# A change to a kernel

A Trainium2 kernel in Tile for eight cores. Each change is traced through the code before it is run; then its result is given, and at the end why.

## The inputs

From the reference program:

~~~python
D_MODEL = 1024
BATCH = 1
SEQ = 1024
DEPTH = 1
HEAD_DIM = 64
N_Q_HEADS = 8
N_KV_HEADS = 2
Q_PER_KV = N_Q_HEADS // N_KV_HEADS
ATTN_WIDTH = N_Q_HEADS * HEAD_DIM
KV_WIDTH = N_KV_HEADS * HEAD_DIM
WINDOW = 128
ATTN_BLOCK = WINDOW
CONV_WIDTH = D_MODEL // 2
CONV_KERNEL = 31
MIX_WIDTH = ATTN_WIDTH + CONV_WIDTH
IN_WIDTH = ATTN_WIDTH + 2 * KV_WIDTH + 2 * CONV_WIDTH
N_EXPERTS = 32
TOP_K = 4
D_EXPERT = D_MODEL
SWIGLU_LIMIT = 7.0
SWIGLU_ALPHA = 1.702
EXPERT_BLOCK = 128
RMS_EPS = 1e-5
LN_EPS = 1e-5
kernel_name = "hymba_conformer_swa_sink_moe"
_drawn_inputs = setup_float32
def setup_float32(seed: int = 0) -> dict:
    key = jax.random.key(0)
    ks = jax.random.split(key, 24)
    f32 = jnp.float32
    def nrm(k, shape, scale):
        return jax.random.normal(k, shape, f32) * scale
    L = DEPTH
    return {
        "x": nrm(ks[0], (BATCH, SEQ, D_MODEL), 1.0),
        "g_mix": 1.0 + nrm(ks[1], (L, D_MODEL), 0.02),
        "w_in": nrm(ks[2], (L, D_MODEL, IN_WIDTH), D_MODEL ** -0.5),
        "b_in": nrm(ks[3], (L, IN_WIDTH), 0.02),
        "sinks": nrm(ks[4], (L, N_Q_HEADS), 0.5),
        "w_dw": nrm(ks[5], (L, CONV_KERNEL, CONV_WIDTH), CONV_KERNEL ** -0.5),
        "b_dw": nrm(ks[6], (L, CONV_WIDTH), 0.02),
        "ln_g": 1.0 + nrm(ks[7], (L, CONV_WIDTH), 0.02),
        "ln_b": nrm(ks[8], (L, CONV_WIDTH), 0.02),
        "g_attn_out": 1.0 + nrm(ks[9], (L, ATTN_WIDTH), 0.02),
        "g_conv_out": 1.0 + nrm(ks[10], (L, CONV_WIDTH), 0.02),
        "w_out": nrm(ks[11], (L, MIX_WIDTH, D_MODEL), MIX_WIDTH ** -0.5),
        "b_out": nrm(ks[12], (L, D_MODEL), 0.02),
        "g_ffn": 1.0 + nrm(ks[13], (L, D_MODEL), 0.02),
        "w_router": nrm(ks[14], (L, D_MODEL, N_EXPERTS), D_MODEL ** -0.5),
        "b_router": nrm(ks[15], (L, N_EXPERTS), 0.01),
        "w1": nrm(ks[16], (L, N_EXPERTS, D_MODEL, 2 * D_EXPERT), D_MODEL ** -0.5),
        "b1": nrm(ks[17], (L, N_EXPERTS, 2 * D_EXPERT), 0.02),
        "w2": nrm(ks[18], (L, N_EXPERTS, D_EXPERT, D_MODEL), D_EXPERT ** -0.5),
        "b2": nrm(ks[19], (L, N_EXPERTS, D_MODEL), 0.02),
        "g_final": 1.0 + nrm(ks[20], (D_MODEL,), 0.02),
    }
def setup_float32(seed=0):
    import zlib
    import numpy as np
    out = dict(_drawn_inputs(seed))
    spreads = {}
    factors = {'sinks': 4.76, 'b_router': 2.713, 'b1': 6.849, 'b2': 7.955, 'g_final': 2.95}
    for name, (base, spread) in spreads.items():
        noise = np.random.default_rng([zlib.crc32(name.encode()), seed]).standard_normal(out[name].shape)
        drawn = base * np.exp(spread * noise) if base else spread * noise
        out[name] = __import__('jax').numpy.asarray(drawn.astype(out[name].dtype))
    for name, factor in factors.items():
        out[name] = (out[name] * factor).astype(out[name].dtype)
    return out
def setup_inputs():
    return {k: jnp.asarray(v).astype(jnp.bfloat16) for k, v in setup_float32(0).items()}
~~~

## The kernel

This version passes the check below. Parts that the changes do not touch are left out, as marked.

~~~python
# ... lines 1 to 6 stand in the diff
ALU = mybir.AluOpType
AX = mybir.AxisListType
SH = ("core_a", "core_b", "hbm")
# ... lines 10 to 15 stand in the diff
        "b1": (None, SH, None),
        "w2": (None, SH, None, None),
    }
def kernel(tc, ins, outs):
    nc = tc.nc
    V, S, T, P = nc.vector, nc.scalar, nc.tensor, nc.gpsimd
# ... lines 22 to 28 stand in the diff
    mk = np.zeros((8, 128, 272), np.float32)
    mk[:, :, :128] = np.where(ii[None, :] > ii[:, None], 0.0, NEG)[None]
    mk[:, :, 128:256] = np.where(ii[None, :] <= ii[:, None], 0.0, NEG)[None]
    mk[0, :, :128] = NEG
    mk[1:, :, 256] = 1.0
    mask_t = nc.inline_tensor(mk.reshape(1024, 272).astype(bfnp), name="mask_t")
    tid_t = nc.inline_tensor((ii[:, None] + 128 * np.arange(8)[None, :]).astype(np.float32), name="tid_t")
    pid = nc.sync.partition_id()
    from contextlib import ExitStack
    with ExitStack() as stk:
        keep = stk.enter_context(tc.tile_pool(name="keep", bufs=1))
        dpool = stk.enter_context(tc.tile_pool(name="dram", bufs=1, space=DRAM))
        wpool = stk.enter_context(tc.tile_pool(name="wp", bufs=1))
        h_all = dpool.tile([1024, 1024], bf, name="h_all")
        part = [dpool.tile([1152, 512], bf, name=f"part{i}") for i in range(2)]
        identf = keep.tile([128, 161], f32, name="identf")
        mhalf = keep.tile([128, 1], f32, name="mhalf")
        ident = keep.tile([128, 128], bf, name="ident")
        x_mid = keep.tile([128, 1024], f32, name="x_mid")
        gfinB = keep.tile([128, 1024], bf, name="gfinB")
        b1T = keep.tile([128, 2, 32], f32, name="b1T")
        b2s = keep.tile([32, 1024], bf, name="b2s")
        GT = keep.tile([32, 128], f16, name="GT")
        cnt_i = keep.tile([128, 8], i32, name="cnt_i")
# ... lines 53 to 62 stand in the diff
            r = pool.tile([128, 1], f32, name="rs_r", tag="rs_r", bufs=8)
            P.tensor_tensor(r[:], v[:], mhalf[:], op=ALU.pow)
            if post != 1.0:
                V.tensor_scalar(r[:], r[:], post, None, op0=ALU.mult)
            return r
        def after(d, other, why):
            tc.add_manual_dep(d.ins, other.ins.name,
                              mybir.DependencyInfo(mybir.DependencyClass.Sync, mybir.DependencyReason.DATA), reason=why)
        wchunks = []
        prev = []
        extra = []
        gatekeeper = []
        def load_chunk():
# ... lines 76 to 82 stand in the diff
            if c < 4:
                src = ins["w1"][0, e].rearrange("(k p) f -> p k f", p=128)[:, :, c * 512:(c + 1) * 512]
            else:
                src = ins["w2"][0, e].rearrange("(k p) f -> p k f", p=128)[:, :, (c - 4) * 512:(c - 3) * 512]
            for h in range(2):
                d = nc.sync.dma_start(out=t[:, 4 * h:4 * h + 4, :], in_=src[:, 4 * h:4 * h + 4, :])
                if len(prev) >= 3:
                    after(d, prev[-3], "keep the DMA queue short")
                if gatekeeper:
                    after(d, gatekeeper[0], "let the routing exchange go first")
                prev.append(d)
            wchunks.append(t)
        with ExitStack() as sa:
            A = sa.enter_context(tc.tile_pool(name="A", bufs=1))
            psA = sa.enter_context(tc.tile_pool(name="psA", bufs=1, space=PSUM))
# ... lines 98 to 108 stand in the diff
            rows = A.tile([1, 4864], bf, name="rows")
            wr = A.tile([128, 8, 32], bf, name="wr")
            b1r = A.tile([32, 256], bf, name="b1r")
# ... lines 112 to 121 stand in the diff
            for nme, src in (("b_v", ins["b_in"][0:1, 640:768]), ("sinks", ins["sinks"][0:1, :]),
                             ("b_dw", ins["b_dw"][0:1, :]), ("ln_g", ins["ln_g"][0:1, :]), ("ln_b", ins["ln_b"][0:1, :]),
                             ("b_out", ins["b_out"][0:1, :]), ("g_ffn", ins["g_ffn"][0:1, :]),
                             ("b_router", ins["b_router"][0:1, :]), ("g_final", ins["g_final"][:].unsqueeze(0))):
                n = src.shape[1]
                offs[nme] = (o, o + n)
                rowsrc.append((rows[0:1, o:o + n], src))
                o += n
            P.dma_start(out=wd[:], in_=ins["w_dw"][0])
# ... lines 131 to 143 stand in the diff
                d = nc.sync.dma_start(out=w_in[:, :, a:b], in_=w_in_r[:, :, a:b])
# ... lines 145 to 159 stand in the diff
            uT = A.tile([128, 8, 256], f16, name="uT")
            vT = A.tile([128, 38], f32, name="vT")
            xs = {}
            V.tensor_copy(ident[:], id16)
            for ti, xt in ((1, xo), (0, xh)):
                sq = A.tile([128, 1024], bf, name="sq", tag="sq", bufs=1)
                ssq = A.tile([128, 1], f32, name="ssq", tag="ssq", bufs=2)
                S.activation(sq[:], xt[:], AF.Square, accum_out=ssq[:])
                r = rstd(A, ssq[:], 1024, 1e-5)
                u = A.tile([128, 1024], f16, name="u", tag="u", bufs=2)
                V.tensor_scalar(u[:], xt[:], r[:], None, op0=ALU.mult)
                xs[ti] = u
                if ti == 1:
                    vps = tr([128, 1024], bf, "vps")
                    T.transpose(vps[:, 0:38], vr[0:38, :], ident[0:38, 0:38])
                    V.tensor_copy(vT[:], vps[:, 0:38])
# ... lines 176 to 183 stand in the diff
            qT = A.tile([128, 4, 128], f16, name="qT")
            perm = A.tile([128, 128], f16, name="perm")
            V.tensor_copy(perm[:, 0:64], cbs[:, 64:128])
            V.tensor_copy(perm[:, 64:128], cbs[:, 0:64])
            skB = A.tile([128, 8], f32, name="skB")
            psk = mm([128, 512], "bc")
            T.matmul(psk[:, 0:8], lhsT=ones_bf[0:1, :], rhs=row("sinks"), start=True, stop=True)
            S.copy(skB[:].rearrange("p (g b a) -> p g a b", g=2, b=2), psk[:, 0:8].rearrange("p (g a b) -> p g a b", g=2, a=2))
            pk = mm([128, 256], "pk")
            for k in range(8):
                T.matmul(pk[:], lhsT=w_in[:, k, 512:640], rhs=uT[:, k, :], start=k == 0, stop=k == 7)
            V.tensor_scalar(kT[:], pk[:], vT[:, 12:13], None, op0=ALU.add)
            for ti in range(2):
                pv = mm([128, 128], "pv")
                T.matmul(pv[:], lhsT=ones_bf[0:1, :], rhs=row("b_v"), start=True, stop=False)
# ... lines 199 to 204 left out
            av_h = []
# ... lines 206 to 214 left out
            def att_scores(g):
                sc = psA.tile([128, 4, 256], f32, name="sc", tag="sc")
                for b in range(2):
                    T.matmul(sc[:, 2 * b:2 * b + 2, :], lhsT=ident[:], rhs=mask[:, 0:256].unsqueeze(1).to_broadcast([128, 2, 256]),
                             start=True, stop=False)
                    for a in range(2):
                        h = 4 * g + 2 * a + b
                        ks = kT if g == b else kTs
                        T.matmul(sc[:, 2 * b + a, :], lhsT=qT[64 * b:64 * b + 64, h // 2, :], rhs=ks[64 * b:64 * b + 64, :],
                                 start=False, stop=a == 1)
                gs = slice(4 * g, 4 * g + 4)
                mx = A.tile([128, 4], f32, name="mx", tag="mx", bufs=2)
                V.reduce_max(mx[:], sc[:], axis=AX.X)
                V.tensor_tensor(mx[:], mx[:], skB[:, gs], op=ALU.max)
                V.tensor_scalar(negm[:, gs], mx[:], -1.0, None, op0=ALU.mult)
                V.tensor_tensor(es[:, gs], skB[:, gs], mx[:], op=ALU.subtract)
                pr = A.tile([128, 4, 256], f16, name="pr", tag="pr", bufs=2)
                for j in range(4):
                    S.activation(pr[:, j, :], sc[:, j, :], AF.Exp, bias=negm[:, 4 * g + j:4 * g + j + 1],
                                 accum_out=den[:, 4 * g + j:4 * g + j + 1])
# ... lines 235 to 241 stand in the diff
                    for kt in range(2):
                        T.transpose(pt[:, 2 * j + kt, :], pr[:, j, kt * 128:(kt + 1) * 128], id16)
                pts = A.tile([128, 8, 128], f16, name="pts", tag="pts", bufs=2)
                V.tensor_copy(pts[:], pt[:])
                for j in range(4):
                    h = 4 * g + 2 * (j % 2) + j // 2
                    for kt in range(2):
                        T.matmul(av[:, h * 64:(h + 1) * 64], lhsT=pts[:, 2 * j + kt, :], rhs=vS[:, kt, 64 * g:64 * g + 64],
                                 start=kt == 0, stop=kt == 1)
            uc = A.tile([128, 4, 158], f16, name="uc")
            bgh = A.tile([128, 4], f32, name="bgh")
            V.tensor_scalar(bgh[:], vT[:, 18:22], 0.5, None, op0=ALU.mult)
            hmf = A.tile([128, 1], f32, name="hmf")
            V.tensor_copy(hmf[:], mask[:, 256:257])
            def conv_in(c):
                pa = mm([128, 158], "pa")
                pg = mm([128, 158], "pg")
                for k in range(8):
                    T.matmul(pa[:], lhsT=w_in[:, k, 768 + c * 128:896 + c * 128], rhs=uT[:, k, 98:256], start=k == 0, stop=k == 7)
                for k in range(8):
                    T.matmul(pg[:], lhsT=w_in[:, k, 1280 + c * 128:1408 + c * 128], rhs=uT[:, k, 98:256], start=k == 0, stop=k == 7)
                th = A.tile([128, 158], f32, name="th", tag="th", bufs=2)
                aa = A.tile([128, 158], f32, name="aa", tag="aa", bufs=2)
                S.activation(th[:], pg[:], AF.Tanh, bias=bgh[:, c:c + 1], scale=0.5)
# ... lines 266 to 286 stand in the diff
            for j in range(2, 4):
                q_proj(j)
            make_diag(0)
            conv_in(0)
            pr1 = att_scores(1)
            make_diag(1)
            conv_in(1)
            att_out(0, pr0)
            conv_taps(0)
# ... lines 296 to 298 left out
            S.activation(es[:], es[:], AF.Exp)
            V.tensor_tensor(den[:], den[:], es[:], op=ALU.add)
# ... lines 301 to 309 left out
            def branch_T(src, gcol, base):
                tp = tr([128, 8, 128], f16, "tpb")
# ... lines 312 to 315 left out
            def branch_rms(src, pre, post):
                sq = A.tile([128, 1024], bf, name="sq", tag="sq", bufs=1)
# ... lines 318 to 326 left out
            gffnB = A.tile([128, 1024], bf, name="gffnB")
            brB = A.tile([128, 32], f32, name="brB")
            xb = x_mid
            def bcast(dst, nme, a, b):
                p = mm([128, 512], "bc")
                T.matmul(p[:, 0:b - a], lhsT=ones_bf[0:1, :], rhs=row(nme, a, b), start=True, stop=True)
                S.copy(dst, p[:, 0:b - a])
            bcast(lngB[:], "ln_g", 0, 512)
            bcast(lnbB[:], "ln_b", 0, 512)
            for hf in range(2):
                sl = slice(hf * 512, (hf + 1) * 512)
                pb = mm([128, 512], "bc")
                T.matmul(pb[:], lhsT=ones_bf[0:1, :], rhs=row("b_out", hf * 512, hf * 512 + 512), start=True, stop=True)
                V.tensor_tensor(xb[:, sl], pb[:], xo[:, sl], op=ALU.add)
            for hf in range(2):
                bcast(gffnB[:, hf * 512:(hf + 1) * 512], "g_ffn", hf * 512, hf * 512 + 512)
            bcast(brB[:], "b_router", 0, 32)
            PA = psA.tile([128, 4, 256], f32, name="PA", tag="sc")
            for hf in range(2):
                for k in range(4):
# ... lines 347 to 359 stand in the diff
            S.activation(tz[:], z[:], AF.Tanh, scale=0.5)
            cn = A.tile([128, 512], f16, name="cn")
# ... lines 362 to 368 stand in the diff
                    T.matmul(po[:], lhsT=mixT[:, k, :], rhs=w_out[:, k, hf * 512:(hf + 1) * 512], start=k == 4, stop=k == 7)
                sl = slice(hf * 512, (hf + 1) * 512)
# ... lines 371 to 421 stand in the diff
            sl = mm([128, 36], "sl")
            T.matmul(sl[:], lhsT=upper, rhs=mb[:].rearrange("p r j -> p (r j)"), start=True, stop=False)
            for r in range(8):
                T.matmul(sl[:, (r + 1) * 4:36].rearrange("p (r j) -> p r j", j=4), lhsT=ones_bf[:],
                         rhs=mb[:, r:r + 1, :].to_broadcast([128, 8 - r, 4]), start=False, stop=r == 7)
            Vt = A.tile([128, 8, 4, 3], f16, name="Vt")
            V.memset(Vt[:, :, :, 2], 1.0)
            V.tensor_copy(Vt[:, :, :, 0], tid[:].unsqueeze(2).to_broadcast([128, 8, 4]))
            V.tensor_scalar(Vt[:, :, :, 1], Gr[:], 0.5, None, op0=ALU.mult)
            slf = A.tile([128, 32], f32, name="slf")
            V.scalar_tensor_tensor(slf[:], mb[:, 0:8, :].rearrange("p r j -> p (r j)"), -4096.0, sl[:, 0:32], op0=ALU.mult, op1=ALU.add)
# ... lines 433 to 441 stand in the diff
            for j in range(4):
                oh = []
                for r in range(8):
                    ohs = A.tile([128, 256], f16, name="ohs", tag="ohs", bufs=8)
                    V.tensor_scalar(ohs[:], iota, slf[:, r * 4 + j:r * 4 + j + 1], None, op0=ALU.is_equal)
                    oh.append(ohs)
                for m in range(2):
# ... lines 449 to 455 stand in the diff
            V.scalar_tensor_tensor(sidx[:], vld[:], identf[:, 160:161], tokf[:], op0=ALU.mult, op1=ALU.add)
            b1ps = tr([128, 1024], bf, "b1ps")
            for g in range(2):
                T.transpose(b1ps[:, g * 32:(g + 1) * 32], b1r[:, g::2], ident[0:32, 0:32])
            V.tensor_copy(b1T[:].rearrange("p a b -> p (a b)"), b1ps[:, 0:64])
            V.tensor_scalar(b1T[:, 1, :], b1T[:, 1, :], 1.0, None, op0=ALU.add)
            for hf in range(2):
                bcast(gfinB[:, hf * 512:(hf + 1) * 512], "g_final", hf * 512, hf * 512 + 512)
# ... lines 464 to 490 stand in the diff
                    n = eng.value_load(cnt_i[0:1, col + e:col + e + 1], min_val=1, max_val=hi)
                    reg = eng.shape_register(e + col)
# ... lines 493 to 501 stand in the diff
                for m in range(2):
                    P.indirect_dma_start(out=xg[(e % 2) * 2 + m][:], out_offset=None, in_=h_all[:, :],
                                         in_offset=bass.IndirectOffsetOnAxis(ap=gidx[:, e * 2 + m:e * 2 + m + 1], axis=0))
            def transposes(e):
                xT = M.tile([128, 8, 256], bf, name="xT", tag="xT", bufs=2)
                for m in range(2):
                    g = xg[(e % 2) * 2 + m]
                    tp = psM.tile([128, 8, 128], bf, name="tpm", tag="tpm", bufs=2)
                    for k in range(8):
                        T.transpose(tp[:, k, :], g[:, k * 128:(k + 1) * 128], ident[:])
                    (V.tensor_copy if m == 0 else S.copy)(xT[:, :, m * 128:(m + 1) * 128], tp[:])
                return xT
            def mm1(e, xT):
                ac = act[e % 2]
                for ft in range(8):
                    w = wchunks[e * 6 + ft // 2]
                    ph = psM.tile([128, 2, 256], f32, name="ph", tag="ph", bufs=3)
                    for gl_ in range(2):
                        for k in range(8):
                            c0 = (ft % 2) * 256 + gl_
                            T.matmul(ph[:, gl_, :].shape_from_register(shT[e]), lhsT=w[:, k, c0:c0 + 255:2],
                                     rhs=xT[:, k, :].shape_from_register(shT[e]), start=k == 0, stop=k == 7)
                    a, b, c = (sw[ft % 2][:, q, :] for q in range(3))
                    bc = e * 8 + ft
                    V.tensor_scalar(a.shape_from_register(shV[e]), ph[:, 0, :].shape_from_register(shV[e]),
                                    b1T[:, 0, bc:bc + 1], 7.0, op0=ALU.add, op1=ALU.min)
                    S.activation(c.shape_from_register(shS[e]), a.shape_from_register(shS[e]), AF.Tanh, scale=0.851)
                    V.tensor_scalar(b.shape_from_register(shV[e]), ph[:, 1, :].shape_from_register(shV[e]),
                                    b1T[:, 1, bc:bc + 1], 8.0, op0=ALU.add, op1=ALU.min)
# ... lines 531 to 556 stand in the diff
            for e in range(4):
                mm1(e, xT)
                if e < 3:
                    xT = transposes(e + 1)
                    if e + 2 < 4:
                        gather(e + 2)
                mm2(e)
# ... lines 564 to 593 stand in the diff
~~~

## The check

Each version is built for the chip and then run in the instruction-level simulator with its race detector on. The run must end, and the outputs must be finite and agree with the reference within bounds. A version can fail by a data race, a semaphore race, a deadlock, NaN or inf, wrong values, a read of memory that it has not written, or a refusal by the build. The simulator fills memory that was never written with NaN and refuses most reads of bytes that still belong to an earlier tile. Tile gives a tile its slot at its first write; tiles of one tag take their slots in the order in which the code first writes them, while other ready work may be reordered; a deadlock over slots is found when the kernel is built.

## Change 1, to the kernel above

~~~diff
--- before.py
+++ after.py
@@ -1,6 +1,8 @@
 import numpy as np
 import ml_dtypes
 from concourse import bass, mybir
+from concourse.libnrt import ArmIdentity
+from concourse.kernels.custom_comms.operand import get_peer_info
 dt = mybir.dt
 bf, f32, f16, i32, u32 = dt.bfloat16, dt.float32, dt.float16, dt.int32, dt.uint32
 AF = mybir.ActivationFunctionType
@@ -10,6 +12,13 @@
 GROUPS = [list(range(8))]
 CAP = 256
 NEG = -1e30
+def physical_of(arm, rank):
+    node = arm.logical - arm.logical % 8 + rank
+    for k in range(128):
+        other = ArmIdentity(k, n=128)
+        if other.logical == node:
+            return other.pa
+    raise ValueError(node)
 def input_shard_spec():
     return {
         "w1": (None, SH, None, None),
@@ -22,7 +31,8 @@
     PSUM, DRAM = bass.MemoryType.PSUM, bass.MemoryType.DRAM
     bfnp = ml_dtypes.bfloat16
     ii = np.arange(128)
-    cb = np.concatenate([np.eye(128), ii[:, None] < ii[None, :], np.tile(np.arange(256)[None, :], (128, 1))], axis=1)
+    cb = np.concatenate([np.eye(128), ii[:, None] < ii[None, :], np.tile(np.arange(256)[None, :], (128, 1)),
+                         (ii[:, None] % 64) == np.arange(64)[None, :]], axis=1)
     cb_t = nc.inline_tensor(cb.astype(np.float16), name="cb_t")
     cf = np.concatenate([np.eye(128), np.tile(np.arange(32)[None], (128, 1)), 1024.0 + ii[:, None]], axis=1)
     cf_t = nc.inline_tensor(cf.astype(np.float32), name="cf_t")
@@ -53,10 +63,12 @@
         gidx = keep.tile([128, 8], u32, name="gidx")
         sidx = keep.tile([128, 8], u32, name="sidx")
         gate = keep.tile([128, 8], f32, name="gate")
+        yr = [keep.tile([128, 1024], bf, name=f"yr{i}") for i in range(2)]
+        sw = [keep.tile([128, 3, 256], bf, name=f"sw{i}") for i in range(2)]
         SLOT = 8192
         w_in = wpool.tile([128, 8, 1792], bf, name="w_in", offset=6 * SLOT)
-        diag = wpool.tile([128, 4, 31, 128], f16, name="diag", offset=10 * SLOT)
-        w_out = wpool.tile([128, 8, 1024], bf, name="w_out", offset=14 * SLOT)
+        diag = wpool.tile([128, 4, 31, 64], f16, name="diag", offset=10 * SLOT)
+        w_out = wpool.tile([128, 8, 1024], bf, name="w_out", offset=12 * SLOT)
         def rstd(pool, ssq, n, eps, post=1.0, pre=1.0):
             v = pool.tile([128, 1], f32, name="rs_v", tag="rs_v", bufs=4)
             V.tensor_scalar(v[:], ssq, pre / n, eps, op0=ALU.mult, op1=ALU.add)
@@ -76,7 +88,7 @@
             i = len(wchunks)
             e, c = divmod(i, 6)
             slot = i if i < 18 else i - 18
-            if slot < 16:
+            if slot < 14:
                 t = wpool.tile([128, 8, 512], bf, name=f"wc{i}", offset=slot * SLOT)
             else:
                 t = extra[0].tile([128, 8, 512], bf, name=f"wc{i}")
@@ -98,11 +110,11 @@
             def tr(shape, dtp, name):
                 return psA.tile(shape, dtp, name=name, tag="tr", bufs=2)
             def mm(shape, name):
-                return psA.tile(shape, f32, name=name, tag="mm", bufs=3)
+                return psA.tile(shape, f32, name=name, tag="mm", bufs=2)
             xh = A.tile([128, 1024], bf, name="xh")
             xo = A.tile([128, 1024], bf, name="xo")
-            cbs = A.tile([128, 512], f16, name="cbs")
-            id16, upper, iota = cbs[:, 0:128], cbs[:, 128:256], cbs[:, 256:512]
+            cbs = A.tile([128, 576], f16, name="cbs")
+            id16, upper, iota, id64 = cbs[:, 0:128], cbs[:, 128:256], cbs[:, 256:512], cbs[:, 512:576]
             vr = A.tile([38, 128], bf, name="vr")
             wd = A.tile([31, 512], bf, name="wd")
             mask = A.tile([128, 272], bf, name="mask")
@@ -112,10 +124,13 @@
             tid = A.tile([128, 8], f32, name="tid")
             nc.sync.dma_start(out=xo[:], in_=ins["x"][0, bass.ds(pid * 128, 128), :])
             nc.scalar.dma_start(out=cbs[:], in_=cb_t[:, :])
+            V.memset(mhalf[:], -0.5)
+            warm = A.tile([128, 1], f32, name="warm")
             nc.sync.dma_start(out=xh[:], in_=ins["x"][0, bass.ds(((pid + 7) % 8) * 128, 128), :])
             for a, b, src in ((0, 8, ins["g_mix"][0]), (8, 22, ins["b_in"][0, :]), (22, 26, ins["g_attn_out"][0]),
                               (26, 30, ins["g_conv_out"][0]), (30, 38, ins["g_ffn"][0])):
-                nc.scalar.dma_start(out=vr[a:b, :], in_=src.rearrange("(a b) -> a b", b=128))
+                (nc.scalar if a < 30 else P).dma_start(out=vr[a:b, :], in_=src.rearrange("(a b) -> a b", b=128))
+            S.activation(warm[:], mhalf[:], AF.Tanh)
             offs = {}
             o = 0
             rowsrc = []
@@ -131,13 +146,7 @@
             for dst, src in rowsrc[:2]:
                 P.dma_start(out=dst, in_=src)
             P.dma_start(out=mask[:], in_=mask_t[bass.ds(nc.gpsimd.partition_id() * 128, 128), :])
-            for dst, src in rowsrc[2:]:
-                P.dma_start(out=dst, in_=src)
-            P.dma_start(out=identf[:], in_=cf_t[:, :])
-            P.dma_start(out=wr[:], in_=ins["w_router"][0].rearrange("(k p) e -> p k e", p=128))
-            P.dma_start(out=tid[:], in_=tid_t[:, :])
-            P.dma_start(out=b1r[:], in_=ins["b1"][0].rearrange("e (c n) -> (e c) n", n=256))
-            P.dma_start(out=b2s[:], in_=ins["b2"][0])
+            P.dma_start(out=rowsrc[2][0], in_=rowsrc[2][1])
             w_in_r = ins["w_in"][0].rearrange("(k p) f -> p k f", p=128)
             w_out_r = ins["w_out"][0].rearrange("(k p) f -> p k f", p=128)
             for a, b in ((512, 768), (0, 256), (256, 512), (768, 1024), (1280, 1536), (1024, 1280), (1536, 1792)):
@@ -145,15 +154,25 @@
                 if len(prev) >= 3:
                     after(d, prev[-3], "keep the DMA queue short")
                 prev.append(d)
+            for dst, src in rowsrc[3:]:
+                nc.sync.dma_start(out=dst, in_=src)
+            nc.sync.dma_start(out=identf[:], in_=cf_t[:, :])
+            nc.sync.dma_start(out=wr[:], in_=ins["w_router"][0].rearrange("(k p) e -> p k e", p=128))
+            nc.sync.dma_start(out=tid[:], in_=tid_t[:, :])
+            nc.sync.dma_start(out=b1r[:], in_=ins["b1"][0].rearrange("e (c n) -> (e c) n", n=256))
+            nc.sync.dma_start(out=b2s[:], in_=ins["b2"][0])
             for hf in range(4):
                 d = nc.sync.dma_start(out=w_out[:, hf * 2:hf * 2 + 2, :], in_=w_out_r[:, hf * 2:hf * 2 + 2, :])
                 after(d, prev[-3], "keep the DMA queue short")
                 prev.append(d)
             ones_bf = A.tile([128, 128], f16, name="ones_bf")
             V.memset(ones_bf[:], 1.0)
-            V.memset(mhalf[:], -0.5)
             zt = A.tile([128, 512], bf, name="zt")
             V.memset(zt[:], 0.0)
+            for t in sw:
+                V.memset(t[:], 0.0)
+            lg = A.tile([128, 36], f32, name="lg")
+            V.memset(lg[:], -3e38)
             def row(nme, a=0, b=None):
                 s, e = offs[nme]
                 return rows[0:1, s + a:(s + b if b is not None else e)]
@@ -176,8 +195,10 @@
                 tp = tr([128, 8, 128], f16, "tp")
                 for k in range(8):
                     T.transpose(tp[:, k, :], u[:, k * 128:(k + 1) * 128], id16)
-                V.tensor_tensor(uT[:, :, ti * 128:(ti + 1) * 128], tp[:],
-                                vT[:, 0:8].unsqueeze(2).to_broadcast([128, 8, 128]), op=ALU.mult)
+                V.tensor_tensor(uT[:, 0:5, ti * 128:(ti + 1) * 128], tp[:, 0:5, :],
+                                vT[:, 0:5].unsqueeze(2).to_broadcast([128, 5, 128]), op=ALU.mult)
+                for k in range(5, 8):
+                    S.activation(uT[:, k, ti * 128:(ti + 1) * 128], tp[:, k, :], AF.Copy, scale=vT[:, k:k + 1])
             kT = A.tile([128, 256], f16, name="kT")
             kTs = A.tile([128, 256], f16, name="kTs")
             vS = A.tile([128, 2, 128], f16, name="vS")
@@ -235,7 +256,7 @@
                 return pr
             def att_out(g, pr):
                 if not av_h:
-                    av_h.append(mm([128, 512], "av"))
+                    av_h.append(psA.tile([128, 512], f32, name="av", tag="mm", bufs=2))
                 av = av_h[0]
                 pt = tr([128, 8, 128], f16, "pt")
                 for j in range(4):
@@ -266,21 +287,25 @@
                 V.tensor_scalar(aa[:], pa[:], vT[:, 14 + c:15 + c], None, op0=ALU.add)
                 V.scalar_tensor_tensor(uc[:, c, :], th[:], 1.0, aa[:], op0=ALU.add, op1=ALU.mult)
                 V.tensor_scalar(uc[:, c, 0:30], uc[:, c, 0:30], hmf[:], None, op0=ALU.mult)
-            wdT = A.tile([128, 4, 32], f32, name="wdT")
+            wdT = A.tile([128, 4, 32], f16, name="wdT")
             wps = tr([128, 1024], bf, "wps")
             for c in range(4):
                 T.transpose(wps[:, c * 32:c * 32 + 31], wd[:, c * 128:(c + 1) * 128], ident[0:31, 0:31])
             V.tensor_scalar(wdT[:, :, 0:31], wps[:, 0:128].rearrange("p (c t) -> p c t", c=4)[:, :, 0:31], 0.5, None, op0=ALU.mult)
-            cv = psA.tile([128, 512], f32, name="cv", tag="cv")
+            cvs = [psA.tile([128, 4, 64], f32, name=f"cv{h}", tag=f"cv{h}") for h in range(2)]
             def make_diag(c):
-                for t in range(31):
-                    (P if t % 4 == 3 else V).tensor_scalar(diag[:, c, t, :], id16, wdT[:, c, t:t + 1], None, op0=ALU.mult)
+                V.tensor_tensor(diag[:, c], id64.unsqueeze(1).to_broadcast([128, 31, 64]),
+                                wdT[:, c, 0:31].unsqueeze(2).to_broadcast([128, 31, 64]), op=ALU.mult)
             def conv_taps(c):
                 if c == 0:
-                    T.matmul(cv[:], lhsT=ones_bf[0:1, :], rhs=row("b_dw"), start=True, stop=False)
+                    for h in range(2):
+                        T.matmul(cvs[h][:], lhsT=ones_bf[0:1, :],
+                                 rhs=row("b_dw").rearrange("o (c h d) -> o c h d", c=4, h=2)[:, :, h, :], start=True, stop=False)
                 for t in range(31):
-                    T.matmul(cv[:, c * 128:(c + 1) * 128], lhsT=uc[:, c, t:t + 128], rhs=diag[:, c, t, :],
-                             start=False, stop=(t == 30 and c == 3))
+                    for h in range(2):
+                        hs = slice(64 * h, 64 * h + 64)
+                        T.matmul(cvs[h][:, c, :], lhsT=uc[hs, c, t:t + 128], rhs=diag[hs, c, t, :],
+                                 start=False, stop=(t == 30 and c == 3))
             for j in range(2):
                 q_proj(j)
             pr0 = att_scores(0)
@@ -347,13 +372,16 @@
                     T.matmul(PA[:, 2 * hf:2 * hf + 2, :].rearrange("p a b -> p (a b)"), lhsT=mixT[:, k, :],
                              rhs=w_out[:, k, hf * 512:(hf + 1) * 512], start=k == 0, stop=k == 3)
             V.scalar_tensor_tensor(xb[:], PA[:].rearrange("p a b -> p (a b)"), ra[:], xb[:], op0=ALU.mult, op1=ALU.add)
-            st = A.tile([128, 6], f32, name="st")
+            st = A.tile([128, 2, 6], f32, name="st")
             mv = A.tile([128, 2], f32, name="mv")
-            V.bn_stats(st[:], cv[:])
+            for h in range(2):
+                V.bn_stats(st[:, h, :], cvs[h][:].rearrange("p a b -> p (a b)"))
             V.bn_aggr(mv[:], st[:])
             rl = rstd(A, mv[:, 1:2], 1.0, 1e-5)
             z = A.tile([128, 512], f32, name="z")
-            V.tensor_scalar(z[:], cv[:], mv[:, 0:1], rl[:], op0=ALU.subtract, op1=ALU.mult)
+            for h in range(2):
+                V.tensor_scalar(z[:].rearrange("p (c h d) -> p c h d", c=4, h=2)[:, :, h, :], cvs[h][:],
+                                mv[:, 0:1], rl[:], op0=ALU.subtract, op1=ALU.mult)
             V.tensor_tensor(z[:], z[:], lngB[:], op=ALU.mult)
             V.tensor_tensor(z[:], z[:], lnbB[:], op=ALU.add)
             tz = A.tile([128, 512], f32, name="tz")
@@ -362,7 +390,12 @@
             V.scalar_tensor_tensor(cn[:], tz[:], 1.0, z[:], op0=ALU.add, op1=ALU.mult)
             branch_T(cn, 26, 4)
             rc = branch_rms(cn[:], 0.25, 0.5)
+            wrf = A.tile([128, 8, 32], f32, name="wrf")
+            V.tensor_tensor(wrf[:], wr[:], vT[:, 30:38].unsqueeze(2).to_broadcast([128, 8, 32]), op=ALU.mult)
             ss2 = A.tile([128, 2], f32, name="ss2")
+            xmT = A.tile([128, 8, 128], f32, name="xmT")
+            xmg = A.tile([128, 1024], f32, name="xmg")
+            pl = psA.tile([128, 512], f32, name="pl", tag="cv0")
             for hf in range(2):
                 po = mm([128, 512], "po")
                 for k in range(4, 8):
@@ -371,51 +404,46 @@
                 V.scalar_tensor_tensor(x_mid[:, sl], po[:], rc[:], xb[:, sl], op0=ALU.mult, op1=ALU.add)
                 sq = A.tile([128, 1024], bf, name="sq", tag="sq", bufs=1)
                 S.activation(sq[:, 0:512], x_mid[:, sl], AF.Square, accum_out=ss2[:, hf:hf + 1])
+                tf = tr([128, 4, 128], f32, "tf")
+                for k in range(4):
+                    T.transpose(tf[:, k, :], x_mid[:, (4 * hf + k) * 128:(4 * hf + k + 1) * 128], identf[:, 0:128])
+                (V.tensor_copy if hf == 1 else S.copy)(xmT[:, 4 * hf:4 * hf + 4, :], tf[:])
+                V.tensor_tensor(xmg[:, sl], x_mid[:, sl], gffnB[:, sl], op=ALU.mult)
+            for k in range(8):
+                T.matmul(pl[:, 0:32], lhsT=xmT[:, k, :], rhs=wrf[:, k, :], start=k == 0, stop=k == 7)
             ssm = A.tile([128, 1], f32, name="ssm")
             V.tensor_tensor(ssm[:], ss2[:, 0:1], ss2[:, 1:2], op=ALU.add)
             rm = rstd(A, ssm[:], 1024, 1e-5)
-            hb = A.tile([128, 1024], bf, name="hb")
-            V.scalar_tensor_tensor(hb[:], x_mid[:], rm[:], gffnB[:], op0=ALU.mult, op1=ALU.mult)
-            with tc.collective(replica_groups=GROUPS, shared_outs=[h_all[:]], sems=1) as cc:
-                (recv,) = cc.sems
-                inc = cc.remote_dma_broadcast_einops(h_all[:], hb[:], remote_sem=recv, repeat="R p f -> S (R p) f")
-                cc.wait_inc(recv, inc, acquire=[h_all[:]])
-            wrf = A.tile([128, 8, 32], f32, name="wrf")
-            V.tensor_tensor(wrf[:], wr[:], vT[:, 30:38].unsqueeze(2).to_broadcast([128, 8, 32]), op=ALU.mult)
-            xmT = A.tile([128, 8, 128], f32, name="xmT")
+            hb = A.tile([128, 2, 512], bf, name="hb")
+            Gr = A.tile([128, 8, 4], f32, name="Gr")
+            G = A.tile([128, 32], f32, name="G")
             for hf in range(2):
-                tf = tr([128, 4, 128], f32, "tf")
-                for k in range(4):
-                    T.transpose(tf[:, k, :], x_mid[:, (4 * hf + k) * 128:(4 * hf + k + 1) * 128], identf[:, 0:128])
-                S.copy(xmT[:, 4 * hf:4 * hf + 4, :], tf[:])
-            pl = mm([128, 32], "pl")
-            for k in range(8):
-                T.matmul(pl[:], lhsT=xmT[:, k, :], rhs=wrf[:, k, :], start=k == 0, stop=k == 7)
-            lg = A.tile([128, 32], f32, name="lg")
-            V.scalar_tensor_tensor(lg[:], pl[:], rm[:], brB[:], op0=ALU.mult, op1=ALU.add)
+                S.activation(hb[:, hf, :], xmg[:, hf * 512:(hf + 1) * 512], AF.Copy, scale=rm[:])
+            V.scalar_tensor_tensor(lg[:, 0:32], pl[:, 0:32], rm[:], brB[:], op0=ALU.mult, op1=ALU.add)
             m8 = A.tile([128, 8], f32, name="m8")
-            i8 = A.tile([128, 8], u32, name="i8")
-            i8f = A.tile([128, 4], f32, name="i8f")
             nm0 = A.tile([128, 1], f32, name="nm0")
-            V.max(m8[:], lg[:])
+            lgr = A.tile([128, 36], f32, name="lgr")
+            g4 = A.tile([128, 4], f32, name="g4")
+            e32 = A.tile([128, 32], f32, name="e32")
+            gs_ = A.tile([128, 1], f32, name="gs_")
+            V.max(m8[:], lg[:, 0:32])
             V.tensor_scalar(nm0[:], m8[:, 0:1], -1.0, None, op0=ALU.mult)
-            V.max_index(i8[:], m8[:], lg[:])
-            V.tensor_copy(i8f[:], i8[:, 0:4])
-            g4 = A.tile([128, 4], f32, name="g4")
-            gs_ = A.tile([128, 1], f32, name="gs_")
             S.activation(g4[:], m8[:, 0:4], AF.Exp, bias=nm0[:], accum_out=gs_[:])
-            oh4 = A.tile([128, 4, 32], f32, name="oh4")
-            V.tensor_tensor(oh4[:], identf[:, 128:160].unsqueeze(1).to_broadcast([128, 4, 32]), i8f[:].unsqueeze(2).to_broadcast([128, 4, 32]), op=ALU.is_equal)
+            S.activation(e32[:], lg[:, 0:32], AF.Exp, bias=nm0[:])
+            V.memset(m8[:, 4:8], -3e38)
+            V.match_replace(lgr[:], m8[:], lg[:], 3e38)
             V.reciprocal(gs_[:], gs_[:])
-            V.tensor_scalar(g4[:], g4[:], gs_[:], None, op0=ALU.mult)
-            V.tensor_tensor(oh4[:], oh4[:], g4[:].unsqueeze(2).to_broadcast([128, 4, 32]), op=ALU.mult)
-            G = A.tile([128, 32], f32, name="G")
-            gatekeeper.append(V.tensor_reduce(G[:], oh4[:].rearrange("p k e -> p e k"), axis=AX.X, op=ALU.add))
-            Gr = A.tile([128, 8, 4], f32, name="Gr")
-            with tc.collective(replica_groups=GROUPS, shared_outs=[Gr[:]], sems=1) as cc:
-                (recv,) = cc.sems
-                inc = cc.remote_dma_broadcast_einops(Gr[:], G[:], remote_sem=recv, rearrange="R p (S j) -> S p R j")
-                cc.wait_inc(recv, inc, acquire=[Gr[:]])
+            V.tensor_scalar(lgr[:, 0:32], lgr[:, 0:32], 1e38, gs_[:], op0=ALU.is_gt, op1=ALU.mult)
+            gatekeeper.append(V.tensor_tensor(G[:], lgr[:, 0:32], e32[:], op=ALU.mult))
+            with tc.collective(replica_groups=GROUPS, shared_outs=[h_all[:], Gr[:]], sems=3) as cc:
+                hv = h_all[:, :].rearrange("t (a d) -> a t d", a=2)
+                incs = []
+                incs.append(cc.remote_dma_broadcast_einops(hv[0], hb[:, 0, :], remote_sem=cc.sems[0], repeat="R p f -> S (R p) f"))
+                incs.append(cc.remote_dma_broadcast_einops(Gr[:], G[:], remote_sem=cc.sems[1], rearrange="R p (S j) -> S p R j"))
+                incs.append(cc.remote_dma_broadcast_einops(hv[1], hb[:, 1, :], remote_sem=cc.sems[2], repeat="R p f -> S (R p) f"))
+                cc.wait_inc(cc.sems[1], incs[1], acquire=[Gr[:]])
+                cc.wait_inc(cc.sems[0], incs[0], acquire=[h_all[:]])
+                cc.wait_inc(cc.sems[2], incs[2], acquire=[h_all[:]])
             mb = A.tile([128, 9, 4], f16, name="mb")
             V.memset(mb[:], 0.0)
             V.tensor_scalar(mb[:, 0:8, :], Gr[:], 0.0, None, op0=ALU.is_gt)
@@ -433,9 +461,7 @@
             V.tensor_scalar(slf[:], slf[:], 4096.0, None, op0=ALU.add)
             cntf = A.tile([128, 8], f32, name="cntf")
             V.tensor_scalar(cntf[:, 0:4], sl[:, 32:36], 1.0, float(CAP), op0=ALU.max, op1=ALU.min)
-            V.tensor_scalar(cntf[:, 4:8], sl[:, 32:36], 128.0, 511.0, op0=ALU.is_gt, op1=ALU.mult)
-            V.tensor_scalar(cntf[:, 4:8], cntf[:, 4:8], 1.0, None, op0=ALU.add)
-            V.tensor_copy(cnt_i[:], cntf[:])
+            V.tensor_copy(cnt_i[:, 0:4], cntf[:, 0:4])
             vld = A.tile([128, 8], f32, name="vld")
             tokf = A.tile([128, 8], f32, name="tokf")
             pidx = mm([128, 4, 2, 3], "pidx")
@@ -449,7 +475,9 @@
                     for r in range(8):
                         T.matmul(pidx[:, j, m], lhsT=oh[r][:, m * 128:(m + 1) * 128], rhs=Vt[:, r, j], start=r == 0, stop=r == 7)
                 js = slice(2 * j, 2 * j + 2)
-                V.tensor_copy(gidx[:, js], pidx[:, j, :, 0])
+                gk2 = V.tensor_copy(gidx[:, js], pidx[:, j, :, 0])
+                if j == 1:
+                    gatekeeper.append(gk2)
             V.tensor_copy(gate[:].rearrange("p (j m) -> p j m", m=2), pidx[:, :, :, 1])
             V.tensor_scalar(vld[:].rearrange("p (j m) -> p j m", m=2), pidx[:, :, :, 2], -1.0, 1.0, op0=ALU.mult, op1=ALU.add)
             V.tensor_copy(tokf[:].rearrange("p (j m) -> p j m", m=2), pidx[:, :, :, 0])
@@ -464,27 +492,27 @@
             pgt = mm([128, 128], "pgt")
             T.transpose(pgt[0:32, :], G[:], identf[:, 0:128])
             V.tensor_copy(GT[:], pgt[0:32, :])
-            gk = gatekeeper.pop()
+            g_route, g_slots = gatekeeper
+            gatekeeper.clear()
             for i in range(6):
                 load_chunk()
             for hf in range(2):
                 d = nc.sync.dma_start(out=part[hf][:, :].rearrange("(k p) d -> p k d", p=128),
                                       in_=zt[:].unsqueeze(1).to_broadcast([128, 9, 512]))
                 after(d, prev[-3], "keep the DMA queue short")
+                if hf == 1:
+                    after(d, g_route, "let the routing exchange go first")
                 prev.append(d)
-            gatekeeper.append(gk)
+            gatekeeper.append(g_slots)
         with ExitStack() as sm:
             M = sm.enter_context(tc.tile_pool(name="M", bufs=1, reuse_waits="tile"))
             psM = sm.enter_context(tc.tile_pool(name="psM", bufs=1, space=PSUM, reuse_waits="tile"))
             extra.append(M)
             xg = [M.tile([128, 1024], bf, name=f"xg{i}") for i in range(4)]
-            yr = [M.tile([128, 1024], bf, name=f"yr{i}") for i in range(4)]
             act = [M.tile([128, 8, 256], bf, name=f"act{i}") for i in range(2)]
-            sw = [M.tile([128, 3, 256], bf, name=f"sw{i}") for i in range(2)]
-            for t in sw:
+            yT = [M.tile([128, 8, 256], bf, name=f"yT{i}") for i in range(2)]
+            for t in yT:
                 V.memset(t[:], 0.0)
-            for i in (1, 3):
-                P.memset(yr[i][:], 0.0)
             def shapes(eng, col, hi):
                 out = []
                 for e in range(4):
@@ -493,9 +521,9 @@
                     eng.move_shape([reg], [((1, n),)])
                     out.append(reg)
                 return out
-            shT, shT2 = shapes(T, 0, CAP), shapes(T, 4, 512)
+            shT = shapes(T, 0, CAP)
             shV = shapes(V, 0, CAP)
-            shS, shS2 = shapes(S, 0, CAP), shapes(S, 4, 512)
+            shS = shapes(S, 0, CAP)
             while len(wchunks) < 24:
                 load_chunk()
             def gather(e):
@@ -531,26 +559,30 @@
                     V.scalar_tensor_tensor(c, c, 1.0, a, op0=ALU.add, op1=ALU.mult)
                     V.scalar_tensor_tensor(ac[:, ft, :], b, -6.0, c, op0=ALU.max, op1=ALU.mult)
             def mm2(e):
-                ac = act[e % 2]
+                ac, yt = act[e % 2], yT[e % 2]
                 for hf in range(2):
                     w = wchunks[e * 6 + 4 + hf]
+                    for q in range(2):
+                        py = psM.tile([128, 2, 256], f32, name="py", tag="py", bufs=3)
+                        for a in range(2):
+                            dt_ = 2 * q + a
+                            for ft in range(8):
+                                T.matmul(py[:, a, :].shape_from_register(shT[e]), lhsT=w[:, ft, dt_ * 128:(dt_ + 1) * 128],
+                                         rhs=ac[:, ft, :].shape_from_register(shT[e]), start=ft == 0, stop=ft == 7)
+                            S.activation(yt[:, hf * 4 + dt_, :].shape_from_register(shS[e]), py[:, a, :].shape_from_register(shS[e]), AF.Copy)
                     for m in range(2):
-                        py = psM.tile([128, 512], f32, name="py", tag="py", bufs=3)
-                        y = yr[(e % 2) * 2 + m][:, hf * 512:(hf + 1) * 512]
-                        for ft in range(8):
-                            if m == 0:
-                                T.matmul(py[:], lhsT=ac[:, ft, 0:128], rhs=w[:, ft, :], start=ft == 0, stop=ft == 7)
-                            else:
-                                T.matmul(py[:].shape_from_register(shT2[e]), lhsT=ac[:, ft, 128:256],
-                                         rhs=w[:, ft, :].shape_from_register(shT2[e]), start=ft == 0, stop=ft == 7)
+                        tp = psM.tile([128, 8, 128], bf, name="tpm", tag="tpm", bufs=2)
+                        for k in range(4):
+                            T.transpose(tp[:, k, :], yt[:, hf * 4 + k, m * 128:(m + 1) * 128], ident[:])
+                        y = yr[m][:, hf * 512:(hf + 1) * 512]
                         gcol = gate[:, e * 2 + m:e * 2 + m + 1]
+                        yin = tp[:, 0:4, :].rearrange("p a b -> p (a b)")
                         if m == 0:
-                            S.activation(y, py[:], AF.Copy, scale=gcol)
+                            S.activation(y, yin, AF.Copy, scale=gcol)
                         else:
-                            S.activation(y.shape_from_register(shS2[e]), py[:].shape_from_register(shS2[e]), AF.Copy, scale=gcol)
-                    for m in range(2):
+                            V.tensor_scalar(y, yin, gcol, None, op0=ALU.mult)
                         P.indirect_dma_start(out=part[hf][:, :], out_offset=bass.IndirectOffsetOnAxis(ap=sidx[:, e * 2 + m:e * 2 + m + 1], axis=0),
-                                             in_=yr[(e % 2) * 2 + m][:, hf * 512:(hf + 1) * 512], in_offset=None, compute_op=ALU.add)
+                                             in_=y, in_offset=None, compute_op=ALU.add)
             gather(0)
             gather(1)
             xT = transposes(0)
@@ -564,30 +596,37 @@
         with ExitStack() as sf:
             F = sf.enter_context(tc.tile_pool(name="F", bufs=1, reuse_waits="tile"))
             psF = sf.enter_context(tc.tile_pool(name="psF", bufs=1, space=PSUM, reuse_waits="tile"))
+            Ys = [wpool.tile([128, 8, 512], bf, name=f"Y{hf}", offset=(6 + hf) * SLOT) for hf in range(2)]
+            fin = wpool.tile([128, 8, 1024], bf, name="fin", offset=8 * SLOT)
             x2 = F.tile([128, 1024], f32, name="x2")
             sq = F.tile([128, 512], bf, name="sqf", bufs=2)
             ss = F.tile([128, 2], f32, name="ssf")
-            for hf in range(2):
-                Y = F.tile([128, 8, 512], bf, name=f"Y{hf}")
-                with tc.collective(replica_groups=GROUPS, shared_outs=[Y[:]], sems=1) as cc:
-                    (recv,) = cc.sems
-                    inc = cc.remote_dma_broadcast_einops(Y[:], part[hf][0:1024, :], remote_sem=recv, rearrange="R (S p) f -> S p R f")
-                    cc.wait_inc(recv, inc, acquire=[Y[:]])
-                sl = slice(hf * 512, (hf + 1) * 512)
-                pf = psF.tile([128, 512], f32, name="pf", tag="pf", bufs=2)
-                T.matmul(pf[:], lhsT=GT[:], rhs=b2s[:, sl], start=True, stop=False)
-                for r in range(8):
-                    T.matmul(pf[:], lhsT=ident[:], rhs=Y[:, r, :], start=False, stop=r == 7)
-                V.tensor_tensor(x2[:, sl], pf[:], x_mid[:, sl], op=ALU.add)
-                S.activation(sq[:], x2[:, sl], AF.Square, accum_out=ss[:, hf:hf + 1])
-            sm_ = F.tile([128, 1], f32, name="smf")
-            V.tensor_tensor(sm_[:], ss[:, 0:1], ss[:, 1:2], op=ALU.add)
-            rf = rstd(F, sm_[:], 1024, 1e-5)
-            ob = F.tile([128, 1024], bf, name="ob")
-            V.scalar_tensor_tensor(ob[:], x2[:], rf[:], gfinB[:], op0=ALU.mult, op1=ALU.mult)
-            fin = F.tile([128, 8, 1024], bf, name="fin")
-            with tc.collective(replica_groups=GROUPS, shared_outs=[fin[:]], sems=1) as cc:
-                (recv,) = cc.sems
-                inc = cc.remote_dma_broadcast_einops(fin[:], ob[:], remote_sem=recv, repeat="R p f -> S p R f")
-                cc.wait_inc(recv, inc, acquire=[fin[:]])
+            with tc.collective(replica_groups=GROUPS, shared_outs=[Ys[0][:], Ys[1][:], fin[:]], sems=3) as cc:
+                for hf in range(2):
+                    inc = cc.remote_dma_broadcast_einops(Ys[hf][:], part[hf][0:1024, :], remote_sem=cc.sems[hf], rearrange="R (S p) f -> S p R f")
+                    cc.wait_inc(cc.sems[hf], inc, acquire=[Ys[hf][:]])
+                for hf in range(2):
+                    sl = slice(hf * 512, (hf + 1) * 512)
+                    pf = psF.tile([128, 512], f32, name="pf", tag="pf", bufs=2)
+                    T.matmul(pf[:], lhsT=GT[:], rhs=b2s[:, sl], start=True, stop=False)
+                    for r in range(8):
+                        T.matmul(pf[:], lhsT=ident[:], rhs=Ys[hf][:, r, :], start=False, stop=r == 7)
+                    V.tensor_tensor(x2[:, sl], pf[:], x_mid[:, sl], op=ALU.add)
+                    S.activation(sq[:], x2[:, sl], AF.Square, accum_out=ss[:, hf:hf + 1])
+                    V.tensor_tensor(x2[:, sl], x2[:, sl], gfinB[:, sl], op=ALU.mult)
+                sm_ = F.tile([128, 1], f32, name="smf")
+                V.tensor_tensor(sm_[:], ss[:, 0:1], ss[:, 1:2], op=ALU.add)
+                rf = rstd(F, sm_[:], 1024, 1e-5)
+                ob = F.tile([128, 1024], bf, name="ob")
+                V.tensor_scalar(ob[:, 0:640], x2[:, 0:640], rf[:], None, op0=ALU.mult)
+                S.activation(ob[:, 640:1024], x2[:, 640:1024], AF.Copy, scale=rf[:])
+                for arm in tc.SwitchCoreId([mybir.EngineType.Pool], n=128):
+                    r = arm.logical % 8
+                    root = physical_of(arm, 0)
+                    peer = get_peer_info(arm.pa, root)
+                    cc.remote_dma(fin[:, r, :], ob[:], remote_sem=cc.sems[2], pid=peer.peer_pid,
+                                  routing_id=peer.peer_routing_id, dma_engine_mask=peer.peer_dma_mask)
+                    if r == 0:
+                        total = sum(bin(get_peer_info(physical_of(arm, q), root).peer_dma_mask).count("1") for q in range(8))
+                        cc.wait_inc(cc.sems[2], total, acquire=[fin[:]])
             nc.sync.dma_start(out=outs[0][0].rearrange("(r p) f -> p r f", p=128), in_=fin[:])
~~~

### Trace

1. Hunks in order.
- Imports and `physical_of`: core numbering only.
- `cb` gains 64 columns, read as `id64`.
- `yr` and `sw` move to `keep`. `diag` shrinks to 64 columns, and `w_out` moves to 12*SLOT.
- Chunks in `wpool` now end at slot 13.
- Tag `mm` goes from 3 to 2 bufs, and `cv` splits into `cv0` and `cv1`.
- Small loads move from the Pool queue to sync. `mhalf` is set earlier, `warm` is new, and `sw` and `lg` get memsets.
- `uT` scaling is split between Vector and Scalar.
- The convolution becomes two 64-row halves. bn_stats and z follow.
- The router moves before the exchange, with `match_replace` as the selector, and one collective carries three sends.
- `cnt_i[:, 4:8]` goes, and the gatekeeper becomes two instructions.
- `mm2` produces yT, transposes it and scatters it.
- The ending has one collective, with `fin` sent to rank 0 only.

2. Fixed offsets. `diag` is 4*31*64*2 = 15872 B from 81920, ending at 97792, below 12*8192 = 98304. `w_out` takes 16384 B and ends at 114688 = 14*SLOT. `w_in` ends at 49152+28672 = 77824. Nothing live overlaps.

3. Space against the passing version. In phase A, `wpool` gives back 16384, `keep` takes 4096+3072 = 7168, and A grows by roughly 4 KiB (mainly `xmg`). That is a net shrink. In phase M, M loses 8192+3072 and gains 8192 for yT plus two chunks, 16384, a change of +13312. With keep and wpool the net is +4096. M itself is xg 8192, act 8192, yT 8192, xT 8192 and four chunks 32768, or 65536. Adding 114688 and about 17 KiB of keep gives about 197 KB, against about 212,800. It fits.

4. PSUM. psA holds sc 2 banks, tr 2, mm 2, cv0 1 and cv1 1, which is 8. psM holds ph 3, py 3 and tpm 2, which is 8.

5. Do two mm slots deadlock once `av` holds one? `conv_in` writes `pa`, then `pg`. If `av` is live, `pg` needs `pa`'s slot. `pa` is released after `V.tensor_scalar(aa[:], pa[:], ...)`, which reads nothing of `pg`, so ready work can free it. Lines 296-298 are unseen, but either order leaves that exit. In the router, `sl` is finished by `slf` and `cntf` before `pidx`; `bc` and `pgt` then use the other slot. No cycle appears.

6. Convolution algebra. diag[p,c,t,d] = (p%64==d)*w. With hs = 0:64 or 64:128, the matmul gives channel c*128+64h+d. The bias view `"o (c h d) -> o c h d"` picks the same channels, and z writes through the same view. bn_stats covers 256 and 256 values, so an equal-weight aggregate is right. Column 31 of wdT is never read.

7. Is there a row-tile clash in one bank? The halves go to separate banks, cv0 and cv1. The bias matmul into cvs[1] uses row 0, while later taps into cvs[1] use rows 64-127. The Trainium skill (PSUM) forbids different row tiles writing one bank at the same time. The issue order at c=0 is bias h0, bias h1, tap0 h0 (rows 0-63), tap0 h1. Tap0 h0 shares row 0 with bias h1, so it streams after it, and tap0 h1 starts no earlier than tap0 h0, since the TensorE page says matmuls start and end in program order. The writes are separated in time, though only narrowly. A small doubt remains here.

8. Accumulation bits. Each cvs bank has one start=True over the whole output; all taps add. `pl` takes tag cv0 after z has read cvs[0] and starts afresh. In py, a=0 is complete before a=1's start clears the bits, and its data stay.

9. Selector. lg[:, 32:36] holds -3e38 from the memset, while 0:32 is rewritten. After `V.memset(m8[:, 4:8], -3e38)`, the eight match values are the four top logits and four pads, which find the four pad columns. lgr columns hit become 3e38, and `is_gt 1e38` then times 1/sum gives the weight factor. e32 uses the same nm0. The g4 sum reads m8[:, 0:4], which is disjoint from that memset. G is right.

10. Router numbers. `pl` uses x_mid times wr*g_ffn, scaled afterwards by rm. hb is x_mid*gffnB*rm. The algebra equals the earlier code.

11. First collective. hv[0] and hv[1] are disjoint column halves of h_all; sems 0, 1 and 2 each serve one send, so no wait can be met by another's increments. Gr is acquired for mb. The gather reads h_all, which both acquires cover. No semaphore is shared.

12. Gatekeepers. The list holds the G instruction and the j=1 gidx copy. Both are unpacked and cleared before the first six chunks. Later chunks wait for g_slots, which needs only the exchange and Vector/PE work, none of it needing those chunks. No cycle.

13. `mm2` with counts. For n=130, yt columns 0..129 are written and 130..255 hold the memset zeros or older finite values. The transposes read all 256. Slots without a token have gate 0 and go to dump rows through sidx. `act` beyond n is never read. `yr[m]` is fully written in each half before its scatter, and Tile orders the next write behind the scatter's read. shape_register indices 0..3 match the four counts that are written.

14. Operands. The Copy activations that are given a scale take an f32 pointer. tensor_scalar reads bf16 from PSUM, which is allowed, and no Pool instruction has a PSUM operand. `mhalf` is written before `warm` and before rstd.

15. Ending. Ys sits over slots 6,7 and fin over 8,9, formerly expert 1's chunks, long consumed. All three are shared_outs of one collective. The sent mask is get_peer_info(arm.pa, root), and the root's total sums the same masks over q = 0..7, so the wait count matches the increments.

16. Does `outs[0]` on ranks 1..7 read an unwritten fin? There `fin[:, r, :]` goes to the root only, and `if r == 0` guards the wait, yet the last line runs on every core. Locally those bytes hold wc8 and wc9 values: finite, but not the answer. On rank 0 all eight slices arrive before the read. If the check compares every core, ranks 1..7 differ; if it enforces tile ownership there, that read is refused. The printed lines do not say which cores' output is compared, and the shared_outs hand-over may count as a new owner. This stays open.

17. Weighing. The arithmetic, space, banks and semaphores all close. Two doubts remain: the stale `fin` on non-root cores, and more faintly the bias row tile. The riskiest access is the final DMA of `fin`; for the root, `cc.wait_inc(cc.sems[2], total, acquire=[fin[:]])` closes it. The root-only gather is built consistently around rank 0's output, so a pass is the likelier forecast, with an ownership refusal as the main alternative.

Verdict before the run: it passes the check (chance of passing: 66 in 100).

### Result

The version read memory that it had not written, or went out of bounds.

~~~text
concourse.bass_interp.WorkerFailure: Worker process crashed during simulation: 2 (exit code 1), 3 (exit code 1), 4 (exit code 1), 5 (exit code 1), 6 (exit code 1), 7 (exit code 1), 8 (exit code 1)
Worker 2 raised RuntimeError: Attempt to read data for sbuf tensor fin_2615 (id: 194) accessed memory that's potentially conflicting with
- wc8_1297 (line 92, id: 172)
- wc9_1300 (line 92, id: 173)
(Th
~~~

## Trying a fix

Step 16 found it. Workers 2 to 8 are ranks 1 to 7, whose own `fin` receives nothing, so its bytes still belong to `wc8` and `wc9` at slots 8 and 9. The output DMA must run on rank 0 only, behind its wait; the message is cut.

~~~diff
--- before.py
+++ after.py
@@ -630,3 +630,3 @@
                         total = sum(bin(get_peer_info(physical_of(arm, q), root).peer_dma_mask).count("1") for q in range(8))
                         cc.wait_inc(cc.sems[2], total, acquire=[fin[:]])
-            nc.sync.dma_start(out=outs[0][0].rearrange("(r p) f -> p r f", p=128), in_=fin[:])
+                        P.dma_start(out=outs[0][0].rearrange("(r p) f -> p r f", p=128), in_=fin[:])
~~~

Only rank 0 now reads `fin`, on the Pool queue that the switch covers, and that read waits for the arm's announced `total`. No tile grows. Ranks 1 to 7 leave `outs[0]` unwritten, which fails if their outputs are compared, though zeros there would fail as well. A fault in the announced total or a plain DMA inside the arm could still show, but a pass is likelier. Chance of passing: 73 in 100.

The patched version passed the check.

The run confirms that rank 0's read behind its wait passes; the patched version was not run on a chip. The patch cures the fault: seven reads are gone. It gives up the sync queue for the last DMA, and ranks 1 to 7 store nothing. "The output DMA must run on rank 0 only" is too strong: any repair need only keep unwritten `fin` from being read. "Workers 2 to 8 are ranks 1 to 7" is likely, not printed.

## Why change 1 failed

The deciding rule is the stated check: most reads of bytes that still belong to an earlier tile are refused, and the output DMA's read of `fin` was one of them. A wait does not lift it. `cc.wait_inc` only declares a count for dependents, the join pads the other arms up to the largest count, and `acquire=` writes nothing. Before the change, the `repeat=` broadcast pushed every slice to every core, which protected the same last line. On a chip, the unguarded DMAs would store expert weights into `outs[0]`; whether that spoils the result depends on whether the cores share that tensor, which is not printed.

The trace in hindsight. Step 16 found the fault and the right owners, then made the result depend on whether "the check compares every core". That was the wrong question, since the read itself is refused before any comparison. The rule it called conditional is written in The check.

Its other escape, that the `shared_outs` hand-over "may count as a new owner", had no support in the code. Step 17 closed the access for the root alone and forecast a pass from that.

The space sums of step 2 and the bank counts of step 4 recount correctly. Step 7's row-tile doubt about the bias row and tap 0 in `cvs[1]` also stands in the patched version, which passed, so it is not this fault; its claim that the matmul sharing row 0 "streams after" the bias is inference, and the chip is not run.

To carry over. When an all-core broadcast becomes a send to one root, check that every later read of the destination runs only on cores where its bytes have been written, here the root alone: a wait on the receive semaphore does not write the buffer on the other cores.
